# A change to a kernel

A Trainium2 kernel in raw Bass. Each change is traced through the code before it is run; then its result is given, and at the end why.

## The inputs

From the reference program:

~~~python
D_MODEL = 1024
BATCH = 1
SEQ = 1024
DEPTH = 2
CHUNK = 64
N_EVEN = (DEPTH + 1) // 2
N_ODD = DEPTH // 2
A_HEADS = 8
A_KV_HEADS = 2
A_HEAD_DIM = 64
A_WINDOW = 128
A_WIN_CHUNKS = A_WINDOW // CHUNK
ROPE_THETA = 10000.0
B_HEADS = 4
B_HEAD_DIM = 128
B_CONV = 4
NORM_EPS = 1e-6
C_WIDTH = D_MODEL
C_HEADS = 4
C_BLOCK = C_WIDTH // C_HEADS
C_CONV = 4
C_EXP = 8.0
N_GROUPS = 4
EXPERTS_PER_GROUP = 8
N_EXPERTS = N_GROUPS * EXPERTS_PER_GROUP
TOP_K_INNER = 2
D_EXPERT = 512
MOE_BLOCK = 128
DN_ALPHA = (2.0 * DEPTH) ** 0.25
DN_BETA = (8.0 * DEPTH) ** -0.25
LN_EPS = 1e-5
A_Q = A_HEADS * A_HEAD_DIM
A_KV = A_KV_HEADS * A_HEAD_DIM
B_W = B_HEADS * B_HEAD_DIM
HYB_IN = A_Q + 2 * A_KV + 4 * B_W + 2 * B_HEADS
HYB_MIX = A_Q + B_W
HYB_SPLITS = [A_Q, A_Q + A_KV, A_Q + 2 * A_KV, A_Q + 2 * A_KV + 3 * B_W,
              A_Q + 2 * A_KV + 4 * B_W, A_Q + 2 * A_KV + 4 * B_W + B_HEADS]
kernel_name = "hybrid_swa_deltanet_rglru_hmoe"
F32 = jnp.float32
~~~

The reference program's inputs, by name, type and shape:

~~~text
x: float32 [1, 1024, 1024]
positions: int32 [1, 1024]
hyb_w_in: float32 [1, 1024, 2824]
hyb_sinks: float32 [1, 8]
hyb_conv_w: float32 [1, 4, 1536]
hyb_a_log: float32 [1, 4]
hyb_dt_bias: float32 [1, 4]
hyb_norm_g: float32 [1, 128]
hyb_w_out: float32 [1, 1024, 1024]
rec_w_in: float32 [1, 1024, 2048]
rec_conv_w: float32 [1, 4, 1024]
rec_conv_b: float32 [1, 1024]
rec_w_a: float32 [1, 4, 256, 256]
rec_b_a: float32 [1, 1024]
rec_w_x: float32 [1, 4, 256, 256]
rec_b_x: float32 [1, 1024]
rec_lambda: float32 [1, 1024]
rec_w_out: float32 [1, 1024, 1024]
moe_rg_w: float32 [2, 1024, 4]
moe_rg_b: float32 [2, 4]
moe_re_w: float32 [2, 1024, 32]
moe_re_b: float32 [2, 32]
moe_w_gate: float32 [2, 32, 1024, 512]
moe_w_up: float32 [2, 32, 1024, 512]
moe_w_down: float32 [2, 32, 512, 1024]
ln_g: float32 [2, 2, 1024]
ln_b: float32 [2, 2, 1024]
~~~

## The kernel

This version passes the check below. Parts that the changes do not touch are left out, as marked.

~~~python
from contextlib import ExitStack
import numpy as np
import concourse.bass as bass
from concourse import mybir
from concourse.alu_op_type import AluOpType as ALU
ACT = mybir.ActivationFunctionType
F32 = mybir.dt.float32
F32R = mybir.dt.float32r
I32 = mybir.dt.int32
AX = mybir.AxisListType.X
P = 128
SEQ = 1024
D = 1024
NT = SEQ // P
KC = D // P
HALF = 512
A_HEADS, A_KV, A_HD = 8, 2, 64
B_HEADS = 4
CONV = 4
# ... lines 20 to 23 left out
EXPERTS = GROUPS * PER_GROUP
ROUTES = GROUPS + EXPERTS
F = 512
FC = F // P
OVERFLOW = 16
BLOCKS = EXPERTS + OVERFLOW
TABLE = BLOCKS + 2
# ... lines 31 to 38 stand in the diff
def ahead(n, kinds):
    return sum(kind in kinds for kind in KIND[:n])
C_ID, C_UTRI, C_USTRICT, C_ONES = 0, P, 2 * P, 3 * P
C_AMASK = 4 * P
# ... lines 43 to 48 left out
R_SINK, R_ALOG, R_DT, R_NORM = 0, 8, 12, 16
R_ROUTE = 16 + P
N_ROW = R_ROUTE + 2 * ROUTES
# ... lines 52 to 70 left out
    def __init__(self, eng, sem, base=0):
        self.eng, self.sem, self.base, self.n = eng, sem, base, 0
    def link(self, ins):
        self.n += 1
        ins.then_inc(self.sem, 1)
        self.eng.wait_ge(self.sem, self.base + self.n)
def program(nc, a, out):
    ctx = ExitStack()
    with ctx:
        def sb(name, shape, dt=F32, scope=ctx):
            return scope.enter_context(nc.sbuf_tensor(name, shape, dt))
        def sb_both(name, shape, scope=ctx):
            with ExitStack() as passing:
                plain = sb(name, shape, scope=passing)
            return plain, sb(name + "_r", shape, F32R, scope=scope)
        stage_sems = []
        def sem(name):
            stage_sems.append(nc.alloc_semaphore(name))
            return stage_sems[-1]
# ... lines 90 to 94 left out
        y_dram = nc.dram_tensor("expert_rows", (2 * SEQ, D), F32, kind="Internal").ap()
        ps = ctx.enter_context(nc.psum_tensor("ps", [P, 8, HALF], F32))
        h, h_r = sb_both("h", [P, NT, D])
        hT, hT_r = sb_both("hT", [P, KC, SEQ])
        cst = sb("cst", [P, N_CONST])
        rows = sb("rows", [P, N_ROW])
# ... lines 101 to 104 left out
        m = Machine(nc, a, sb, sb_both, sem, ps, h, h_r, hT, hT_r, cst, rows, gates, src_idx, dst_idx, ctl, h_dram, y_dram)
# ... lines 106 to 111 left out
        w_ch = tuple(nc.alloc_sbuf_tensor_at(x, [P, 2, KC, P], dt, offset=place) for x, dt in (("rw_ch", F32), ("rw_ch_r", F32R)))
        for layer in range(2):
            y = (hT, None, hT_r, None)
            if layer == 1:
                place = (nc.sbuf_usable_end - 4 * KC * SEQ) // 64 * 64
                gate = nc.alloc_sbuf_tensor_at("gelu", [P, KC, SEQ], F32, offset=place)
# ... lines 118 to 121 left out
            with experts:
                raw = sb(f"raw{layer}", [P, EARLY, PIECE], scope=experts)
# ... lines 124 to 128 left out
class Machine:
    def __init__(self, nc, a, sb, sb_both, sem, ps, h, h_r, hT, hT_r, cst, rows, gates, src_idx, dst_idx, ctl, h_dram, y_dram):
        self.nc, self.a, self.sb, self.sem = nc, a, sb, sem
        self.sb_both, self.h_r, self.hT_r = sb_both, h_r, hT_r
        self.ps, self.h, self.hT, self.cst, self.rows = ps, h, hT, cst, rows
        self.gates, self.src_idx, self.dst_idx, self.ctl = gates, src_idx, dst_idx, ctl
        self.h_dram, self.y_dram = h_dram, y_dram
    def c(self, at, n=P):
        return self.cst[:, at:at + n]
# ... lines 138 to 148 left out
def hybrid(m, w_out):
    nc, a, sb, sem = m.nc, m.a, m.sb, m.sem
    at_dram = nc.dram_tensor("key_products", (NT, B_HEADS, P // SUB, SUB, SUB), F32, kind="Internal").ap()
    bt_dram = nc.dram_tensor("beta_rows", (NT * B_HEADS, P), F32, kind="Internal").ap()
# ... lines 153 to 159 stand in the diff
        g_raw = sb("g_raw", [P, NT, B_HEADS], scope=scope)
        Gc = sb("Gc", [P, NT, B_HEADS], scope=scope)
        glast = sb("glast", [P, NT, B_HEADS], scope=scope)
        attnT = m.hT[:, 4:8, :]
        kbg, kg = (m.h[:, 4 * k:4 * k + 4, :].rearrange("p a (b h w) -> p (a b) h w", b=2, h=B_HEADS) for k in range(2))
# ... lines 165 to 168 left out
        with inner:
            qT = sb("qT", [P, 4, SEQ], scope=inner)
            kT = sb("kT", [P, SEQ], scope=inner)
            v_tok = sb("v_tok", [P, NT, P], scope=inner)
            project(m, qT, kT, v_tok, z, bkq, bkq_r, vb, vb_r, beta, g_raw)
            inverse = Inverse(m, inner, at_dram, bt_dram, t_dram, s_sys, s_inv)
            delta_keys(m, bkq, kbg, kg, attnT, beta, g_raw, Gc, glast, at_dram, bt_dram, s_sys, joins, inverse)
            attention(m, qT, kT, v_tok, inverse, joins)
        delta_net(m, z, bkq, vb, kbg, kg, attnT, beta, glast, joins, w_out)
def project(m, qT, kT, v_tok, z, bkq, bkq_r, vb, vb_r, beta, g_raw):
    nc, a, sb, sem, ps, hT = m.nc, m.a, m.sb, m.sem, m.ps, m.hT
# ... lines 180 to 190 stand in the diff
        x_lo = m.hT_r
        w_hi_first = vb_r[:, 0:4].rearrange("p t i f -> p (t i f)").rearrange("p (j c w) -> p j c w", j=2, w=P)
        w_hi_later = m.h_r[:, 0:2, :].rearrange("p j (c w) -> p j c w", w=P)
        LATER = LAST_ROTARY + 4
        w_hi = lambda n: (w_hi_first if n < LATER else w_hi_later)[:, n % 2]
        cos, sin, pos = m.h[:, 0, :], m.h[:, 1, :], m.h[:, 2, :].bitcast(I32)
        raw = sb("raw", [P, 2, CONV - 1 + SEQ], scope=scope)
# ... lines 198 to 217 stand in the diff
        PI = float(np.float32(3.1415925))
        with nc.Block() as block:
            @block.sync
            def _(sp):
                sp.dma_start(w_vs[:], a["w_vs"]).then_inc(s_wv, 16)
# ... lines 223 to 373 stand in the diff
            def _(v):
                steps = Steps(v, s_dve)
                steps.link(v.memset(eps[:], NORM_EPS))
                v.memset(raw[:, :, 0:CONV - 1], 0.0).then_inc(zero, 1)
                for q in range(4):
                    cols = slice(2 * q * P, 2 * (q + 1) * P)
                    v.wait_ge(proj, 2 * q + 2)
# ... lines 381 to 390 stand in the diff
                steps.link(v.tensor_scalar(angle, sin, m.c(C_INV, 1), None, ALU.mult))
                two_pi = 2.0 * np.pi
                p1 = 6.28125
                p2 = float(np.float32(np.round((two_pi - p1) * 2 ** 20) / 2 ** 20))
                p3 = float(np.float32(two_pi - p1 - p2))
                magic = float(1.5 * 2 ** 23)
                for k, dst in enumerate((sin, cos)):
# ... lines 398 to 406 left out
                    if k:
                        last.then_inc(ang, 1)
                    else:
                        steps.link(last)
                v.wait_ge(evac, NT)
                x = soft[:, 0, :]
                dt_row = m.rows[:, None, R_DT:R_DT + 4].to_broadcast([P, NT, 4])
# ... lines 414 to 458 stand in the diff
                        for k in range(1, CONV):
                            ins = v.scalar_tensor_tensor(acc, raw[:, n % 2, k:k + SEQ], conv_w[:, i, k:k + 1], acc,
                                                         ALU.mult, ALU.add)
# ... lines 462 to 475 stand in the diff
    C = P // 2
    with scope:
        s = sb("scores", [P, 3, A_HEADS, P], scope=scope)
        pT = sb("pT", [P, 2, A_HEADS, P], scope=scope)
# ... lines 480 to 482 left out
        turned, p_out, mixed, y_done = (sem(f"att_{x}") for x in ("p_turned", "p_out", "pv_done", "y_done"))
        s_dve, s_v, before = sem("att_dve"), sem("att_v_back"), sem("att_v_zero")
        sunk, shared, spread, share_out = (sem(f"att_{x}") for x in ("sunk", "shared", "spread", "share_out"))
        share = sb("att_share", [P, 2, HALF], scope=scope)
        sink, below = m.rows[:, R_SINK:R_SINK + 8], mx[:, 0, 4, :]
        raw = lambda t: ps[:, 2 * (t % 2):2 * (t % 2) + 2, :].rearrange("p b (h w) -> p (b h) w", w=P)
        with nc.Block() as block:
            @block.sync
            def _(sp):
                sp.dma_start(v_back[C:, :, :], v_tok[0:C, :, :]).then_inc(s_v, 16)
                sp.dma_start(v_back[0:C, 1:, :], v_tok[C:, 0:NT - 1, :]).then_inc(s_v, 16)
                inverse.load(sp)
                sp.wait_ge(joins.zero, 3)
# ... lines 496 to 509 left out
            def _(pe):
# ... lines 511 to 534 left out
                def shares(t):
# ... lines 536 to 543 left out
                    mm.then_inc(spread, 1)
                def values(t):
# ... lines 546 to 549 left out
                    if t:
                        pe.wait_ge(y_done, t)
# ... lines 552 to 635 left out
SUB = 32
def delta_keys(m, bkq, kbg, kg, attnT, beta, g_raw, Gc, glast, at_dram, bt_dram, s_sys, joins, inverse):
    nc, sb, sem, ps = m.nc, m.sb, m.sem, m.ps
    scope = ExitStack()
    H = B_HEADS
# ... lines 641 to 647 left out
        summed, gc_out, bg_exp, bg_out, b_turned, bt_out = (sem(f"dk_{x}") for x in
            ("summed", "gc", "bg_exp", "bg", "b_turned", "bt"))
# ... lines 650 to 652 left out
        bank = lambda b: ps[:, b, :].rearrange("p (h w) -> p h w", w=P)
        col = lambda x: x[:, :, None].to_broadcast([P, H, P])
        span = lambda t: slice(t * P, (t + 1) * P)
# ... lines 656 to 763 left out
        sb, sem = m.sb, m.sem
# ... lines 765 to 789 left out
        rows, cols = SUB - 1 - j, j + 1
# ... lines 791 to 810 left out
        self.bkq, self.t_dram, self.s_inv = bkq, t_dram, s_inv
        self.zero = m.sem("dn_zero")
# ... lines 813 to 825 left out
def delta_net(m, z, bkq, vb, kbg, kg, attnT, beta, glast, joins, w_out):
    nc, sb, sem, ps, hT = m.nc, m.sb, m.sem, m.ps, m.hT
    scope = ExitStack()
    H = B_HEADS
    PAIRS = NT // 2
    with scope:
        def tile(name, k=2):
            return sb(name, [P, k, H, P], scope=scope)
        C = P // 2
# ... lines 835 to 843 left out
        ms = sb("ms", [P, 2, H], scope=scope)
        eps = sb("dn_eps", [P, 1], scope=scope)
        norm_g = sb("dn_norm_g", [P, 1], scope=scope)
        bank = lambda b: ps[:, b, :].rearrange("p (h w) -> p h w", w=P)
        head = lambda b, hd: ps[:, b, hd * P:(hd + 1) * P]
        col = lambda x: x[:, :, None].to_broadcast([P, H, P])
        span = lambda t: slice(t * P, (t + 1) * P)
        XB, TB = (lambda t: 2 * (t % 2)), (lambda t: 2 * (t % 2) + 1)
        KV, OB, YB = 4, (lambda t: 5 + t % 2), 7
# ... lines 853 to 859 left out
        y_out, y_turned, y_done = (sem(f"dn_{x}") for x in ("y", "y_turned", "y_done"))
        def stages(p):
            return ((2 * p, 2 * p + 1) if p < PAIRS else (), (2 * p - 2, 2 * p - 1) if p else ())
        with nc.Block() as block:
# ... lines 864 to 873 left out
            def _(pe):
# ... lines 875 to 919 left out
                def write_state(t):
# ... lines 921 to 925 left out
                    if t >= 2:
                        pe.wait_ge(y_out, t - 1)
# ... lines 928 to 931 left out
                def turn_y(t):
                    pe.wait_ge(y_out, t + 1)
                    if t:
                        pe.wait_ge(y_done, t)
# ... lines 936 to 961 left out
            def _(v):
# ... lines 963 to 967 left out
                def scale(t, mm, rows, dst, done):
                    v.wait_ge(mm, t + 1)
                    by_row = beta[rows, t, :, None].to_broadcast([rows.stop - rows.start, H, C])
                    v.tensor_tensor(dst[rows, t % 2], parts(XB(t), rows), by_row, ALU.mult).then_inc(done, 1)
# ... lines 972 to 981 left out
                def values(t):
                    j = t % 2
                    v.wait_ge(p1_mm, t + 1)
                    v.tensor_tensor(v_new[:, j], u[:, j], bank(KV), ALU.subtract).then_inc(v_out, 1)
# ... lines 986 to 993 left out
                    ins.then_inc(s_out, 1)
                def finish(t):
                    j = t % 2
                    v.wait_ge(rms_out, t + 1)
# ... lines 998 to 1005 stand in the diff
                        scale(t, x5_mm, slice(0, P), X5, x5_out)
                    for t in use[:1]:
# ... lines 1008 to 1013 stand in the diff
                        scale(t, x6_mm, LOWER, X6, x6_out)
                    for t in use[1:]:
                        values(t)
                    for t in join:
                        join_last(t)
                    for t in use[1:]:
# ... lines 1020 to 1025 stand in the diff
                act.wait_ge(s_norm, 16)
                def copy_uw(t):
                    j = t % 2
                    act.wait_ge(uw_mm, t + 1)
                    if t >= 2:
                        act.wait_ge(v_out, t - 1)
                    act.activation(wT[:, j], bank(XB(t)), ACT.Copy)
                    act.activation(u[:, j], bank(TB(t)), ACT.Copy).then_inc(uw_out, 1)
                def rms(t):
                    j = t % 2
                    act.wait_ge(o_mm, t + 1)
                    if t >= 2:
                        act.wait_ge(y_out, t - 1)
# ... lines 1039 to 1042 left out
                    act.activation(ms[:, j], ms[:, j], ACT.Sqrt, scale=1.0 / P, bias=eps[:, 0:1]).then_inc(rms_out, 1)
                def copy_y(t):
                    act.wait_ge(y_turned, t + 1)
                    act.activation(hT[:, 4:8, span(t)], bank(YB), ACT.Copy, scale=norm_g[:, 0:1]).then_inc(y_done, 1)
# ... lines 1047 to 1054 left out
def recurrent(m, gate, gate_r, w_first):
    nc, a, sb, sem, ps, hT = m.nc, m.a, m.sb, m.sem, m.ps, m.hT
    scope = ExitStack()
    with scope:
        w_ch, w_lo = w_first
        w_hi = sb("rw_hi", [P, 2, KC, P], F32R, scope=scope)
        x_hi = sb("rx_hi", [P, KC, SEQ], F32R, scope=scope)
        x_lo = m.hT_r
# ... lines 1063 to 1071 left out
        raw = gate[:, 5:KC, :].rearrange("p c s -> p (c s)")[:, 0:2 * (CONV - 1 + SEQ)].rearrange("p (j s) -> p j s", j=2)
        s_vec, s_ax, s_w = sem("vec_in"), sem("ax_in"), [sem(f"rw_in{j}") for j in range(2)]
        proj, evac, conv, zero = sem("r_proj"), sem("r_evac"), sem("r_conv"), sem("r_zero")
        s_dve, ax_mm, ax_out, decays, scanned = sem("r_dve"), sem("ax_mm"), sem("ax_out"), sem("r_decays"), sem("scanned")
        x_taken, x_split, w_taken, w_split = (sem(x) for x in ("rx_taken", "rx_split", "rw_taken", "rw_split"))
        lam_in, lam_exp, rate_out, rooted, prepared = (sem(x) for x in ("lam_in", "lam_exp", "rate_out", "rooted", "prepared"))
# ... lines 1078 to 1082 left out
        with nc.Block() as block:
# ... lines 1084 to 1089 left out
            def _(sp):
                sp.dma_start(vec[:], a["rec_vec"]).then_inc(s_vec, 16)
                for n in range(2, N):
                    sp.wait_ge(proj, n - 1)
                    sp.dma_start(w_ch[:, n % 2], a["rec_w_ch"][n]).then_inc(s_w[n % 2], 16)
# ... lines 1095 to 1103 left out
            def _(pe):
                def project_chunk(n):
                    j = n % 2
                    pe.wait_ge(w_split, n + 1)
                    if n >= 2:
                        pe.wait_ge(evac, n - 1)
# ... lines 1110 to 1201 left out
                def split_w(n):
                    v.wait_ge(w_taken, n + 1)
                    take_low(v, w_lo[:, n % 2], w_ch[:, n % 2], w_hi[:, n % 2]).then_inc(w_split, 1)
# ... lines 1205 to 1275 left out
def three(pe, out, lhs, rhs, start, stop):
    pe.matmul(out, lhs[0], rhs[0], start=start, stop=False)
    pe.matmul(out, lhs[0], rhs[1], start=False, stop=False)
    return pe.matmul(out, lhs[1], rhs[0], start=False, stop=stop)
def take_low(v, low, whole, high):
    return v.tensor_tensor(low, whole, high.bitcast(F32), ALU.subtract)
# ... lines 1282 to 1286 left out
        self.varied, self.rooted, self.scaled, self.normed, self.gained, self.ready = (
            m.sem(f"{name}_{x}") for x in ("varied", "rooted", "scaled", "normed", "gained", "ready"))
# ... lines 1289 to 1305 left out
        act.activation(x, x, ACT.Identity, scale=st[:, 15:16], bias=st[:, 16:17]).then_inc(self.normed, 1)
# ... lines 1307 to 1314 left out
        sb = lambda x, shape: m.sb(f"{x}_rt{layer}", shape, scope=scope)
# ... lines 1316 to 1320 left out
        self.one = sb("one", [P, 2, NT, EXPERTS])
        self.seen = sb("seen", [P, 3, EXPERTS])
def mix_and_route(m, layer, raw, landed, y, route, half_there):
    nc, a, sb, sem, ps, h, hT, cst = m.nc, m.a, m.sb, m.sem, m.ps, m.h, m.hT, m.cst
    scope = ExitStack()
    n_ = lambda x: f"{x}_o{layer}"
    with scope:
        w_out, w_lo = half_there if half_there else m.sb_both(n_("w_out"), [P, KC, D], scope=scope)
        there = KC // 2 if half_there else 0
        w_hi = sb(n_("w_out_hi"), [P, KC, D], F32R, scope=scope)
# ... lines 1331 to 1340 left out
        both = sb(n_("both"), [P, NT, EXPERTS], scope=scope)
# ... lines 1342 to 1345 left out
        s_w = [sem(n_(f"w_in{n}")) for n in range(KC)]
        y_taken, y_split, w_taken, w_split = (sem(n_(x)) for x in ("y_taken", "y_split", "w_taken", "w_split"))
        proj, summed, varied, rooted, scaled = (sem(n_(x)) for x in ("proj", "summed", "varied", "rooted", "scaled"))
# ... lines 1349 to 1357 left out
        span = lambda t: slice(t * P, (t + 1) * P)
# ... lines 1359 to 1363 left out
        BATCHES = [slice(0, 4), slice(4, 7), slice(7, 8)]
# ... lines 1365 to 1638 left out
        src, steps = w.rearrange("e (p c) f -> p (e c) f", c=KC), KC // 2
    else:
        src, steps = w.rearrange("e (c p) f -> p (e c) f", c=FC), FC // 2
    at = (k % 2) * steps
    sp.dma_start(dst.rearrange("p (c f) -> p c f", c=steps), src[:, at:at + steps, :]).then_inc(landed, 16)
class Overflow:
    def __init__(self, m, layer, route, scope):
        sb = lambda x, shape: m.sb(f"{x}_ov{layer}", shape, scope=scope)
        sem = lambda x: m.sem(f"{x}_ov{layer}")
# ... lines 1648 to 1678 left out
        self.steps = steps = Steps(v, self.s_dve)
        m, rt, ov, link = self.m, self.route, self.ov, steps.link
# ... lines 1681 to 1692 left out
        NK, link = 2 * NT, self.steps.link
        one = self.route.one[:].rearrange("p x t e -> p (x t) e")
# ... lines 1695 to 1697 left out
        link = self.steps.link
# ... lines 1699 to 1709 left out
    def assign(self, v):
        m, link = self.m, self.steps.link
        NK, NB = 2 * NT, self.NB
# ... lines 1713 to 1720 left out
        m, link, NB, ids, cnt = self.m, self.steps.link, self.NB, self.ids, self.cnt
# ... lines 1722 to 1732 left out
        val, none, row = m.ps[:, 5, 0:NB], self.tab[:, 0, :], self.tab[:, 1, :]
# ... lines 1734 to 1740 left out
    def gate(self, v):
        link, gates, vd = self.steps.link, self.m.gates, self.vd
        v.wait_ge(self.exp_out, 1)
        link(v.tensor_reduce(gates[:, 1, :], self.g4[:], AX, ALU.add))
        link(v.tensor_scalar(vd[:, 1, :], vd[:, 0, :], 1.0, None, ALU.add))
        link(v.tensor_tensor(vd[:, 1, :], gates[:, 1, :], vd[:, 1, :], ALU.mult))
        link(v.reciprocal(gates[:, 0, :], vd[:, 1, :]))
        link(v.tensor_tensor(gates[:, 1, :], gates[:, 0, :], vd[:, 0, :], ALU.mult))
def expert_blocks(m, layer, raw, landed, route, out, w_next):
    nc, a, sb, sem, ps, cst, hT = m.nc, m.a, m.sb, m.sem, m.ps, m.cst, m.hT
    scope = ExitStack()
# ... lines 1752 to 1755 left out
        more = sb(n_("raw_more"), [P, RAW - EARLY - 1, PIECE], scope=scope)
        w_hi = sb(n_("w_hi"), [P, SPLIT, PIECE], F32R, scope=scope)
        w_lo = sb(n_("w_lo"), [P, SPLIT, PIECE], F32R, scope=scope)
        with ExitStack() as passing:
            ln_c = sb(n_("ln_c"), [P, 2, D], scope=passing)
        x_hi = sb(n_("x_hi"), [P, 2, KC, P], F32R, scope=scope)
        x_lo = sb(n_("x_lo"), [P, 2, KC, P], F32R, scope=scope)
# ... lines 1763 to 1773 left out
        x_turned, x_high, x_split, silu, hid_out, h_turned, h_high, h_split, y_out, y_free = (sem(n_(q)) for q in
            ("x_turned", "x_high", "x_split", "silu", "hid_out", "h_turned", "h_high", "h_split", "y_out", "y_free"))
# ... lines 1776 to 2025 left out
def combine(m, layer, out, w_next, scope, y, ln, rows_there):
    nc, a, sb, sem, ps, h, hT = m.nc, m.a, m.sb, m.sem, m.ps, m.h, m.hT
# ... lines 2028 to 2035 left out
    s_ln, spread, mixed, summed, varied, rooted, scaled, normed, high_normed = (sem(n_(x)) for x in
# ... lines 2037 to 2040 left out
    span = lambda t: slice(t * P, (t + 1) * P)
# ... lines 2042 to 2048 left out
    def transfer(sp):
        sp.wait_ge(rows_there, 1)
        rows = m.y_dram.rearrange("(k t p) d -> t k p d", k=2, p=P)
# ... lines 2052 to 2099 left out
    def normalise(v):
        steps = Steps(v, s_dve)
        link = steps.link
        link(v.memset(eps[:], LN_EPS))
        for t in range(NT):
            for k in range(2):
                ins = v.tensor_scalar(diag[:, t, k, :], m.c(C_ID), m.gates[:, k, t:t + 1], None, ALU.mult)
            ins.then_inc(spread, 1)
        def gain(t, cols=slice(0, D)):
# ... lines 2109 to 2113 left out
        for t in range(NT):
            st = stats[:, t % 2]
            for hf in range(2):
                x = h[:, t, half(hf)]
                v.wait_ge(mixed, 2 * t + hf + 1)
                v.scalar_tensor_tensor(x, x, ALPHA, ps[:, 2 * (t % 2) + hf, :], ALU.mult, ALU.add).then_inc(summed, 1)
                v.wait_ge(summed, 2 * t + hf + 1)
# ... lines 2121 to 2128 left out
            v.wait_ge(rooted, t + 1)
# ... lines 2130 to 2147 left out
    def root_and_evict(act):
# ... lines 2149 to 2156 left out
        for t in range(NT):
            st = stats[:, t % 2]
            act.wait_ge(varied, t + 1)
            act.activation(st[:, 14:15], st[:, 13:14], ACT.Sqrt, bias=eps[:, 0:1]).then_inc(rooted, 1)
# ... lines 2161 to 2169 left out
def lay_out(x, positions, hyb_w_in, hyb_sinks, hyb_conv_w, hyb_a_log, hyb_dt_bias, hyb_norm_g,
            hyb_w_out, rec_w_in, rec_conv_w, rec_conv_b, rec_w_a, rec_b_a, rec_w_x, rec_b_x,
            rec_lambda, rec_w_out, moe_rg_w, moe_rg_b, moe_re_w, moe_re_b, moe_w_gate, moe_w_up,
            moe_w_down, ln_g, ln_b):
    def by_row(w):
        return w.reshape(P, KC, w.shape[-1])
    def tiles(w):
# ... lines 2177 to 2183 stand in the diff
        "x": x[0],
        "xT": by_row(x[0].T),
        "positions": positions[0],
# ... lines 2187 to 2195 stand in the diff
        "rec_vec": np.stack([cols(v) for v in (*rec_conv_w[0], rec_conv_b[0], rec_b_a[0], rec_b_x[0], rec_lambda[0])], axis=1),
        "w_ax": np.stack([rec_w_a[0], rec_w_x[0]]).reshape(2, 4, 2, P, 2 * P).transpose(3, 0, 1, 2, 4),
        "w_route": np.concatenate([moe_rg_w, moe_re_w], axis=2).reshape(2, KC, P, ROUTES).transpose(0, 2, 1, 3),
        "moe_w_gate": moe_w_gate,
# ... lines 2200 to 2217 left out
~~~

## The check

Each version is built for the chip and then run in the instruction-level simulator with its race detector on. The run must end, and the outputs must be finite and agree with the reference within bounds. A version can fail by a data race, a semaphore race, a deadlock, NaN or inf, wrong values, a read of memory that it has not written, or a refusal by the build. The simulator fills memory that was never written with NaN and refuses most reads of bytes that still belong to an earlier tile. The race detector takes semaphore waits and drains, with what follows from them, as order. Queue order serves between TensorE's matmuls and transposes, except in the row-tile case below; on another engine it does not order a compute instruction's write after an earlier compute instruction's read, whatever the distance. It also counts as data races, when nothing orders them, two engines on one PSUM bank and 32-partition quadrant, reads included; two matmuls from different row tiles of one tiling mode into one bank and quadrant; and two Pool instructions in which different Q7 cores both read or both write the same 16 partitions, the cores being counted from each operand's start partition. A wait on an engine's compute instruction covers its earlier compute instructions. Most reads of SBUF or PSUM bytes last written under another tensor's name are refused, padding included.

## Change 1, to the kernel above

~~~diff
--- before.py
+++ after.py
@@ -31,8 +31,8 @@
 NOBODY = 1 << 20
 PIECE = 2048
 RAW, EARLY, SPLIT = 6, 3, 4
-ORDER = [("r", 0), ("q", 0), ("r", 1), ("q", 1), ("r", 2), ("q", 2), ("r", 3), ("r", 4), ("q", 3),
-         ("k", 0), ("v", 0), ("k", 1), ("v", 1), ("k", 2), ("v", 2), ("k", 3), ("v", 3)]
+ORDER = [("z", 0), ("z", 1), ("r", 0), ("q", 0), ("r", 1), ("q", 1), ("r", 2), ("q", 2), ("r", 3), ("r", 4), ("q", 3),
+         ("k", 0), ("k", 1), ("k", 2), ("k", 3), ("v", 0), ("v", 1), ("v", 2), ("v", 3), ("z", 2), ("z", 3)]
 N_CH = len(ORDER)
 KIND = [kind for kind, _ in ORDER]
 LAST_ROTARY = max(n for n in range(N_CH) if KIND[n] == "r")
@@ -153,7 +153,7 @@
     t_dram = nc.dram_tensor("inverses", (2, NT, B_HEADS, P // SUB, SUB, SUB), F32, kind="Internal").ap()
     scope = ExitStack()
     with scope:
-        z = sb("z", [P, NT, HALF], scope=scope)
+        z = sb("z", [P, B_HEADS, SEQ], scope=scope)
         bkq, bkq_r = m.sb_both("bkq", [P, 2, B_HEADS, SEQ], scope=scope)
         vb, vb_r = m.sb_both("vb", [P, NT, B_HEADS, P], scope=scope)
         beta = sb("beta", [P, NT, B_HEADS], scope=scope)
@@ -180,11 +180,9 @@
     scope = ExitStack()
     with scope:
         w_vs = sb("w_vs", [P, KC, P + 8], scope=scope)
-        w_z, w_z_lo = m.sb_both("w_z", [P, KC, HALF], scope=scope)
-        w_z_hi = bkq_r[:, 0, :, :].rearrange("p h (a w) -> p (h a) w", w=HALF)
+        work = sb("work", [P, 4, SEQ], scope=scope)
         w_ch, w_lo = m.sb_both("w_ch", [P, 2, KC, P], scope=scope)
         x_rest = sb("x_rest", [P, 3, SEQ], F32R, scope=scope)
-        ones = sb("ones", [P, P], F32R, scope=scope)
         conv_w = sb("conv_w", [P, 12, CONV], scope=scope)
         x_hi_parts = [(slice(0, 5), m.h_r[:, 3:8, :]), (slice(5, KC), x_rest)]
         x_hi = [m.h_r[:, 3 + c, :] for c in range(5)] + [x_rest[:, c, :] for c in range(3)]
@@ -198,20 +196,19 @@
         small = sb("small", [P, NT, 8], scope=scope)
         eps = sb("eps", [P, 1], scope=scope)
         soft = sb("soft", [P, 6, NT * B_HEADS], scope=scope)
-        acc = w_z[:, 0:2, :].rearrange("p a b -> p (a b)")
-        sq = w_z[:, 2:6, :].rearrange("p (s a) b -> p s (a b)", s=2)
-        tmp = w_z[:, 6:8, :].rearrange("p a b -> p (a b)")
-        sq_hi = m.h_r[:, 2, :]
-        sq_lo = w_z_lo[:, 2:6, :].rearrange("p (s a) b -> p s (a b)", s=2)
+        acc, sq, tmp = work[:, 0, :], work[:, 1:3, :], work[:, 3, :]
+        QUARTER = SEQ // 4
+        norm = m.h[:, 2, 0:2 * QUARTER].rearrange("p (j f) -> p j f", j=2)
+        row = lambda q: slice(SUB * q, SUB * q + 1)
+        group = lambda q: slice(SUB * q, SUB * (q + 1))
+        quarter = lambda q: slice(QUARTER * q, QUARTER * (q + 1))
+        finished = lambda n: ahead(n, "rqkv")
         s_in, s_wv = sem("const_in"), sem("wv_in")
-        s_wz = [sem(f"wz_in{k}") for k in range(2)]
         s_rot = [sem(f"rotated{j}") for j in range(2)]
-        z_taken, z_split, ones_out, sq_taken, sq_split = (sem(x) for x in
-            ("z_taken", "z_split", "ones_out", "sq_taken", "sq_split"))
         s_x = [sem(f"x_in{q}") for q in range(4)]
         s_w = [sem(f"w_ch_in{j}") for j in range(2)]
         proj, evac, post, fin = sem("projected"), sem("evacuated"), sem("posted"), sem("finished")
-        conv, silu = sem("convolved"), sem("activated")
+        conv, silu, inverted, spread = sem("convolved"), sem("activated"), sem("inverted"), sem("norm_spread")
         s_dve, s_act, rooted = sem("proj_dve"), sem("proj_act"), sem("proj_rooted")
         x_taken, x_split, w_taken, w_split = (sem(x) for x in ("x_taken", "x_split", "w_taken", "w_split"))
         ang, trig, soft_in, soft_out, zero = sem("angle"), sem("trig"), sem("soft_in"), sem("soft_out"), sem("padded")
@@ -223,151 +220,137 @@
                 for q in range(4):
                     cols = slice(2 * q * P, 2 * (q + 1) * P)
                     sp.dma_start(hT[:, :, cols], a["xT"][:, :, cols]).then_inc(s_x[q], 16)
-                for k in range(2):
-                    sp.dma_start(w_z[:, 4 * k:4 * k + 4, :], a["w_z"][:, 4 * k:4 * k + 4, :]).then_inc(s_wz[k], 16)
+                for n in range(2):
+                    sp.dma_start(w_ch[:, n], a["w_ch"][n]).then_inc(s_w[n], 16)
                 sp.dma_start(m.cst[:], a["cst"]).then_inc(s_in, 16)
                 sp.dma_start(m.rows[:], a["rows"].partition_broadcast(P)).then_inc(s_in, 16)
                 sp.dma_start(pos, a["positions"].partition_broadcast(P)).then_inc(s_in, 16)
                 sp.dma_start(conv_w[:], a["conv_w"]).then_inc(s_in, 16)
                 def turn_halves(n):
-                    sp.wait_ge(evac, 2 * NT + n + 1)
-                    if n >= 2:
-                        sp.wait_ge(fin, n - 1)
+                    sp.wait_ge(evac, NT + n + 1)
+                    if finished(n - 1):
+                        sp.wait_ge(fin, finished(n - 1))
                     for b in range(4):
                         to, of = SUB * b, SUB * (b ^ 1)
                         sp.dma_start(sq[to:to + SUB, n % 2, :], raw[of:of + SUB, n % 2, CONV - 1:]).then_inc(s_rot[n % 2], 16)
-                for n in range(N_CH):
-                    if n >= 2:
-                        sp.wait_ge(proj, 2 * NT + n - 1)
+                for n in range(2, N_CH):
+                    sp.wait_ge(proj, NT + n - 1)
                     sp.dma_start(w_ch[:, n % 2], a["w_ch"][n]).then_inc(s_w[n % 2], 16)
-                    if n >= 2 and KIND[n - 2] == "r":
+                    if KIND[n - 2] == "r":
                         turn_halves(n - 2)
             @block.tensor
             def _(pe):
                 pe.wait_ge(s_wv, 16)
-                for g in range(2 * NT):
-                    t = g % NT
-                    cols = slice(t * P, (t + 1) * P)
+                for t in range(NT):
                     if t % 2 == 0:
-                        if g < NT:
-                            pe.wait_ge(s_x[t // 2], 16)
-                        else:
-                            pe.wait_ge(x_split, t + 2)
-                    if g >= 4:
-                        pe.wait_ge(evac, g - 3)
+                        pe.wait_ge(s_x[t // 2], 16)
+                    if t >= 4:
+                        pe.wait_ge(evac, t - 3)
                     for c in range(KC):
-                        if g == NT:
-                            pe.wait_ge(z_split, c + 1)
-                        if g < NT:
-                            mm = pe.matmul(ps[:, g % 4, 0:P + 8], hT[:, c, cols], w_vs[:, c, :], start=(c == 0), stop=(c == KC - 1))
-                        else:
-                            mm = three(pe, ps[:, g % 4, :], (x_hi[c][:, cols], x_lo[:, c, cols]),
-                                       (w_z_hi[:, c, :], w_z_lo[:, c, :]), c == 0, c == KC - 1)
+                        mm = pe.matmul(ps[:, t % 4, 0:P + 8], hT[:, c, t * P:(t + 1) * P], w_vs[:, c, :],
+                                       start=(c == 0), stop=(c == KC - 1))
                     mm.then_inc(proj, 1)
                 def main(n):
                     pe.wait_ge(w_split, n + 1)
-                    pe.wait_ge(evac, 2 * NT if n < 2 else 2 * NT + n - 1)
-                    for c in range(KC):
-                        for u in range(2):
-                            cols = slice(u * HALF, (u + 1) * HALF)
-                            mm = three(pe, ps[:, 2 * (n % 2) + u, :], (w_hi(n)[:, c, :], w_lo[:, n % 2, c, :]),
-                                       (x_hi[c][:, cols], x_lo[:, c, cols]), c == 0, c == KC - 1)
+                    pe.wait_ge(evac, NT if n < 2 else NT + n - 1)
+                    for c, u in ([(c, u) for c in range(KC) for u in range(2)] if n else
+                                 [(c, u) for u in range(2) for c in range(KC)]):
+                        cols = slice(u * HALF, (u + 1) * HALF)
+                        if n == 0 and c == 0:
+                            pe.wait_ge(x_split, 4 * u + 4)
+                        mm = three(pe, ps[:, 2 * (n % 2) + u, :], (w_hi(n)[:, c, :], w_lo[:, n % 2, c, :]),
+                                   (x_hi[c][:, cols], x_lo[:, c, cols]), c == 0, c == KC - 1)
                     mm.then_inc(proj, 1)
                 def after(n):
-                    if KIND[n] in "qk":
-                        if ahead(n, "qk") == 0:
-                            pe.wait_ge(s_in, 64)
-                            pe.wait_ge(ones_out, 1)
-                        pe.wait_ge(sq_split, ahead(n, "qk") + 1)
-                    else:
-                        pe.wait_ge(silu, ahead(n, "qkv") + 1)
-                    if n >= 2:
-                        pe.wait_ge(fin, n - 1)
+                    pe.wait_ge(silu, ahead(n, "qkv") + 1)
+                    if finished(n - 1):
+                        pe.wait_ge(fin, finished(n - 1))
                     b = 4 + 2 * (n % 2)
                     if KIND[n] in "qk":
-                        for u in range(2):
-                            cols = slice(u * HALF, (u + 1) * HALF)
-                            pe.matmul(ps[:, b + u, :], ones[:], sq_hi[:, cols], start=True, stop=False)
-                            mm = pe.matmul(ps[:, b + u, :], ones[:], sq_lo[:, n % 2, cols], start=False, stop=True)
+                        for q in range(4):
+                            mm = pe.matmul(ps[group(q), b, 0:QUARTER], m.c(C_ONES, SUB), sq[:, n % 2, quarter(q)],
+                                           start=True, stop=True)
                     else:
                         for t in range(NT):
                             mm = pe.transpose(ps[:, b + t // 4, (t % 4) * P:(t % 4 + 1) * P],
                                               sq[:, n % 2, t * P:(t + 1) * P], m.c(C_ID))
                     mm.then_inc(post, 1)
+                def spread_norm(n):
+                    pe.wait_ge(inverted, ahead(n, "qk") + 1)
+                    for odd in range(2):
+                        if odd:
+                            pe.wait_ge(spread, 4 * ahead(n, "qk") + 2)
+                        for q in (odd, 2 + odd):
+                            pe.matmul(ps[:, 4 + 2 * (n % 2) + q // 2, odd * QUARTER:(odd + 1) * QUARTER], m.c(C_ONES)[row(q), :],
+                                      norm[row(q), n % 2, :], start=True, stop=True).then_inc(spread, 1)
                 for n in range(N_CH):
                     main(n)
-                    if n and KIND[n - 1] != "r":
+                    if n >= 2 and KIND[n - 2] in "qk":
+                        spread_norm(n - 2)
+                    if n and KIND[n - 1] in "qkv":
                         after(n - 1)
-                after(N_CH - 1)
             @block.scalar
             def _(act):
                 steps = Steps(act, s_act)
                 def take_w(n):
                     act.wait_ge(s_w[n % 2], 16 * (n // 2 + 1))
                     if n >= LATER:
-                        act.wait_ge(fin, LAST_ROTARY + 1)
+                        act.wait_ge(fin, finished(LAST_ROTARY + 1))
                     act.activation(w_hi(n), w_ch[:, n % 2], ACT.Copy).then_inc(w_taken, 1)
-                for g in range(2 * NT):
-                    t = g % NT
-                    if g < NT and g % 2 == 0:
-                        q = g // 2
+                for t in range(NT):
+                    if t % 2 == 0:
+                        q = t // 2
                         cols = slice(2 * q * P, 2 * (q + 1) * P)
                         act.wait_ge(s_x[q], 16)
                         for chunks, high in x_hi_parts:
                             act.activation(high[:, :, cols], hT[:, chunks, cols], ACT.Copy).then_inc(x_taken, 1)
-                    if g == NT - 2:
-                        for c in range(KC):
-                            act.wait_ge(s_wz[c // 4], 16)
-                            act.activation(w_z_hi[:, c, :], w_z[:, c, :], ACT.Copy).then_inc(z_taken, 1)
-                    if g == NT:
+                    if t == NT - 2:
                         take_w(0)
                         take_w(1)
-                    act.wait_ge(proj, g + 1)
-                    if g < NT:
-                        steps.link(act.activation(v_tok[:, t, :], ps[:, g % 4, 0:P], ACT.Copy))
-                        act.activation(small[:, t, :], ps[:, g % 4, P:P + 8], ACT.Copy).then_inc(evac, 1)
-                    else:
-                        act.activation(z[:, t, :], ps[:, g % 4, :], ACT.Silu).then_inc(evac, 1)
-                act.wait_ge(ang, 1)
-                act.activation(sin, sin, ACT.Sin).then_inc(trig, 1)
-                act.activation(cos, cos, ACT.Sin).then_inc(trig, 1)
+                    act.wait_ge(proj, t + 1)
+                    steps.link(act.activation(v_tok[:, t, :], ps[:, t % 4, 0:P], ACT.Copy))
+                    act.activation(small[:, t, :], ps[:, t % 4, P:P + 8], ACT.Copy).then_inc(evac, 1)
                 act.wait_ge(evac, NT)
                 act.activation(beta[:], small[:, :, 0:4], ACT.Sigmoid).then_inc(soft_out, 1)
-                act.wait_ge(soft_in, 1)
-                act.activation(soft[:, 1, :], soft[:, 1, :], ACT.Exp, scale=-1.0).then_inc(soft_out, 1)
-                act.wait_ge(s_in, 64)
-                act.activation(soft[:, 5, 0:4], m.rows[:, R_ALOG:R_ALOG + 4], ACT.Exp).then_inc(soft_out, 1)
-                act.activation(ones[:], m.c(C_ONES), ACT.Copy).then_inc(ones_out, 1)
-                act.wait_ge(zero, 1)
+                def tables():
+                    act.wait_ge(ang, 1)
+                    act.activation(sin, sin, ACT.Sin).then_inc(trig, 1)
+                    act.activation(cos, cos, ACT.Sin).then_inc(trig, 1)
+                    act.wait_ge(soft_in, 1)
+                    act.activation(soft[:, 1, :], soft[:, 1, :], ACT.Exp, scale=-1.0).then_inc(soft_out, 1)
+                    act.wait_ge(s_in, 64)
+                    act.activation(soft[:, 5, 0:4], m.rows[:, R_ALOG:R_ALOG + 4], ACT.Exp).then_inc(soft_out, 1)
+                    act.wait_ge(zero, 1)
                 def root(n):
                     act.wait_ge(post, ahead(n, "qkv") + 1)
-                    act.wait_ge(fin, n)
-                    act.activation(tmp.rearrange("p (u f) -> p u f", u=2), ps[:, 4 + 2 * (n % 2):6 + 2 * (n % 2), :],
+                    if finished(n - 1):
+                        act.wait_ge(fin, finished(n - 1))
+                    act.activation(norm[:, n % 2, :], ps[:, 4 + 2 * (n % 2), 0:QUARTER],
                                    ACT.Sqrt, bias=eps[:, 0:1]).then_inc(rooted, 1)
                 for n in range(N_CH):
-                    act.wait_ge(proj, 2 * NT + n + 1)
-                    if n >= 2 and KIND[n - 2] == "r":
-                        act.wait_ge(fin, n - 1)
-                    elif n >= 2:
-                        act.wait_ge(conv, ahead(n - 2, "qkv") + 1)
-                    act.activation(raw[:, n % 2, CONV - 1:].rearrange("p (u f) -> p u f", u=2),
-                                   ps[:, 2 * (n % 2):2 * (n % 2) + 2, :], ACT.Copy).then_inc(evac, 1)
+                    kind, i = ORDER[n]
+                    act.wait_ge(proj, NT + n + 1)
+                    out = ps[:, 2 * (n % 2):2 * (n % 2) + 2, :]
+                    if kind == "z":
+                        act.activation(z[:, i, :].rearrange("p (u f) -> p u f", u=2), out, ACT.Silu).then_inc(evac, 1)
+                    else:
+                        if n >= 2 and KIND[n - 2] == "r":
+                            act.wait_ge(fin, finished(n - 1))
+                        elif n >= 2 and KIND[n - 2] != "z":
+                            act.wait_ge(conv, ahead(n - 2, "qkv") + 1)
+                        act.activation(raw[:, n % 2, CONV - 1:].rearrange("p (u f) -> p u f", u=2), out, ACT.Copy).then_inc(evac, 1)
                     if n and KIND[n - 1] in "qk":
                         root(n - 1)
                     if n + 2 < N_CH:
                         take_w(n + 2)
-                    kind, i = ORDER[n]
-                    if kind != "r":
+                    if n == 0:
+                        tables()
+                    if kind in "qkv":
                         act.wait_ge(conv, ahead(n, "qkv") + 1)
                         if kind != "v":
                             kq = int(kind == "q")
                             steps.link(act.activation(bkq[:, kq, i, :], acc, ACT.Silu))
                             act.activation(sq[:, n % 2, :], bkq[:, kq, i, :], ACT.Square).then_inc(silu, 1)
-                            act.wait_ge(silu, ahead(n, "qkv") + 1)
-                            summed = [b for b in range(n) if KIND[b] in "qk"]
-                            if summed:
-                                act.wait_ge(post, ahead(summed[-1], "qkv") + 1)
-                            act.activation(sq_hi, sq[:, n % 2, :], ACT.Copy).then_inc(sq_taken, 1)
                         else:
                             act.activation(sq[:, n % 2, :], acc, ACT.Silu).then_inc(silu, 1)
             @block.vector
@@ -381,10 +364,11 @@
                     for k, (chunks, high) in enumerate(x_hi_parts):
                         v.wait_ge(x_taken, 2 * q + k + 1)
                         take_low(v, x_lo[:, chunks, cols], hT[:, chunks, cols], high[:, :, cols]).then_inc(x_split, 1)
-                    if q == 2:
-                        for c in range(KC):
-                            v.wait_ge(z_taken, c + 1)
-                            take_low(v, w_z_lo[:, c, :], w_z[:, c, :], w_z_hi[:, c, :]).then_inc(z_split, 1)
+                def split_w(n):
+                    v.wait_ge(w_taken, n + 1)
+                    take_low(v, w_lo[:, n % 2], w_ch[:, n % 2], w_hi(n)).then_inc(w_split, 1)
+                split_w(0)
+                split_w(1)
                 v.wait_ge(s_in, 64)
                 turns, angle = raw[:, 0, CONV - 1:], raw[:, 1, CONV - 1:]
                 steps.link(v.tensor_copy(sin, pos))
@@ -414,45 +398,44 @@
                 steps.link(v.tensor_tensor(x.rearrange("p (t f) -> p t f", f=4), small[:, :, 4:8], dt_row, ALU.add))
                 steps.link(v.tensor_scalar(soft[:, 2, :], x, -1.0, None, ALU.mult))
                 v.tensor_tensor(soft[:, 1, :], x, soft[:, 2, :], ALU.max).then_inc(soft_in, 1)
-                def split_w(n):
-                    v.wait_ge(w_taken, n + 1)
-                    take_low(v, w_lo[:, n % 2], w_ch[:, n % 2], w_hi(n)).then_inc(w_split, 1)
-                split_w(0)
-                split_w(1)
+                split_w(2)
                 v.wait_ge(soft_out, 3)
                 log1p_steps(v, steps, soft[:, 1, :], soft[:, 1, :], soft[:, 2, :], soft[:, 3, :], soft[:, 4, :])
                 steps.link(v.scalar_tensor_tensor(x, x, 0.0, soft[:, 1, :], ALU.max, ALU.add))
                 rate = soft[:, 5:6, 0:4].to_broadcast([P, NT, 4])
                 steps.link(v.tensor_tensor(g_raw[:], x.rearrange("p (t f) -> p t f", f=4), rate, ALU.mult))
                 steps.link(v.tensor_scalar(g_raw[:], g_raw[:], -1.0, None, ALU.mult))
-                v.wait_ge(evac, 2 * NT)
                 v.wait_ge(trig, 2)
                 def finish_tile(n):
                     kind, i = ORDER[n]
+                    both = ps[:, 4 + 2 * (n % 2):6 + 2 * (n % 2), :]
                     if kind == "r":
                         v.wait_ge(s_rot[n % 2], 64 * (1 + sum(KIND[b] == "r" for b in range(n % 2, n, 2))))
-                    else:
-                        v.wait_ge(post, ahead(n, "qkv") + 1)
-                    both = ps[:, 4 + 2 * (n % 2):6 + 2 * (n % 2), :]
-                    if kind == "r":
                         dst = qT[:, i, :] if i < 4 else kT[:]
                         steps.link(v.tensor_tensor(dst, raw[:, n % 2, CONV - 1:], cos, ALU.mult))
                         steps.link(v.tensor_tensor(tmp, sq[:, n % 2, :], sin, ALU.mult))
                         v.tensor_tensor(dst, dst, tmp, ALU.add).then_inc(fin, 1)
-                    elif kind != "v":
-                        kq = int(kind == "q")
-                        v.wait_ge(rooted, ahead(n, "qk") + 1)
-                        steps.link(v.reciprocal(tmp, tmp))
-                        v.scalar_tensor_tensor(bkq[:, kq, i, :], tmp, P ** -0.5 if kq else 1.0, bkq[:, kq, i, :],
-                                               ALU.mult, ALU.mult).then_inc(fin, 1)
                     else:
+                        v.wait_ge(post, ahead(n, "qkv") + 1)
                         v.tensor_tensor(vb[:, :, i, :], both.rearrange("p u (t f) -> p (u t) f", f=P),
                                         beta[:, :, i:i + 1].to_broadcast([P, NT, P]), ALU.mult).then_inc(fin, 1)
+                def invert_norm(n):
+                    v.wait_ge(rooted, ahead(n, "qk") + 1)
+                    v.reciprocal(norm[:, n % 2, :], norm[:, n % 2, :]).then_inc(inverted, 1)
+                def divide(n):
+                    kind, i = ORDER[n]
+                    kq = int(kind == "q")
+                    dst = bkq[:, kq, i, :].rearrange("p (u f) -> p u f", u=2)
+                    v.wait_ge(spread, 4 * (ahead(n, "qk") + 1))
+                    v.scalar_tensor_tensor(dst, ps[:, 4 + 2 * (n % 2):6 + 2 * (n % 2), :], P ** -0.5 if kq else 1.0, dst,
+                                           ALU.mult, ALU.mult).then_inc(fin, 1)
                 for n in range(N_CH):
                     kind, i = ORDER[n]
-                    if kind != "r":
+                    if n >= 2 and KIND[n - 2] in "qk":
+                        divide(n - 2)
+                    if kind in "qkv":
                         i += 4 * "qkv".index(kind)
-                        v.wait_ge(evac, 2 * NT + n + 1)
+                        v.wait_ge(evac, NT + n + 1)
                         if ahead(n, "qkv"):
                             v.wait_ge(silu, ahead(n, "qkv"))
                         steps.link(v.tensor_scalar(acc, raw[:, n % 2, 0:SEQ], conv_w[:, i, 0:1], None, ALU.mult))
@@ -462,14 +445,12 @@
                             if k < CONV - 1:
                                 steps.link(ins)
                         ins.then_inc(conv, 1)
-                    if n + 2 < N_CH:
+                    if 0 < n < N_CH - 2:
                         split_w(n + 2)
-                    if n:
+                    if n and KIND[n - 1] in "rv":
                         finish_tile(n - 1)
-                    if kind in "qk":
-                        v.wait_ge(sq_taken, ahead(n, "qk") + 1)
-                        take_low(v, sq_lo[:, n % 2, :], sq[:, n % 2, :], sq_hi).then_inc(sq_split, 1)
-                finish_tile(N_CH - 1)
+                    if n and KIND[n - 1] in "qk":
+                        invert_norm(n - 1)
 def attention(m, qT, kT, v_tok, inverse, joins):
     nc, sb, sem, ps, hT = m.nc, m.sb, m.sem, m.ps, m.hT
     scope = ExitStack()
@@ -998,8 +979,11 @@
                     if t >= 2:
                         v.wait_ge(y_turned, t - 1)
                     steps.link(v.reciprocal(ms[:, j], ms[:, j]))
-                    steps.link(v.tensor_tensor(o[:, j], bank(OB(t)), col(ms[:, j]), ALU.mult))
-                    v.tensor_tensor(o[:, j], o[:, j], z[:, t, :].rearrange("p (h w) -> p h w", w=P), ALU.mult).then_inc(y_out, 1)
+                    v.tensor_tensor(o[:, j], bank(OB(t)), col(ms[:, j]), ALU.mult).then_inc(y_out, 1)
+                def gate(t):
+                    v.wait_ge(y_done, t + 1)
+                    y = hT[:, 4:8, span(t)]
+                    v.tensor_tensor(y, y, z[:, :, span(t)], ALU.mult)
                 for p in range(PAIRS + 1):
                     join, use = stages(p)
                     for t in join:
@@ -1008,6 +992,9 @@
                         values(t)
                     for t in join:
                         join_first(t)
+                    if p >= 2:
+                        for t in stages(p - 1)[1]:
+                            gate(t)
                     for t in use[:1]:
                         next_state(t)
                     for t in join:
@@ -1020,6 +1007,8 @@
                         next_state(t)
                     for t in use:
                         finish(t)
+                for t in stages(PAIRS)[1]:
+                    gate(t)
             @block.scalar
             def _(act):
                 act.wait_ge(zeroed, 1)
@@ -2177,7 +2166,7 @@
         return by_row(w).reshape(P, KC, -1, P).transpose(2, 0, 1, 3)
     w = hyb_w_in[0]
     q = w[:, 0:512].reshape(D, 2, 4, A_HD).transpose(0, 2, 1, 3).reshape(D, 512)
-    ch = np.concatenate([q, w[:, 512:640], w[:, 768:2304]], axis=1)
+    ch = np.concatenate([q, w[:, 512:640], w[:, 768:2816]], axis=1)
     cols = lambda v: v.reshape(KC, P).T
     rec = rec_w_in[0]
     out = {
@@ -2187,9 +2176,8 @@
         "cst": constants(),
         "rows": np.concatenate([hyb_sinks[0], hyb_a_log[0], hyb_dt_bias[0], hyb_norm_g[0],
                                 moe_rg_b[0], moe_re_b[0], moe_rg_b[1], moe_re_b[1]]),
-        "w_ch": tiles(ch)[[{"r": 0, "q": 5, "k": 9, "v": 13}[kind] + i for kind, i in ORDER]],
+        "w_ch": tiles(ch)[[{"r": 0, "q": 5, "k": 9, "v": 13, "z": 17}[kind] + i for kind, i in ORDER]],
         "w_vs": by_row(np.concatenate([w[:, 640:768], w[:, 2816:2824]], axis=1)),
-        "w_z": by_row(w[:, 2304:2816]),
         "conv_w": hyb_conv_w[0].T.reshape(12, P, CONV).transpose(1, 0, 2),
         "w_out": np.stack([hyb_w_out[0], rec_w_out[0]]).reshape(2, KC, P, D).transpose(0, 2, 1, 3),
         "rec_w_ch": tiles(np.concatenate([rec[:, D:], rec[:, :D]], axis=1)),
~~~

### Trace

1. Hunks in order.
 - ORDER: four z tiles added, 21 in all. z0, z1 are 0 and 1; r sits at 2, 4, 6, 8, 9; q at 3, 5, 7, 10; k at 11-14; v at 15-18; z2, z3 at 19 and 20.
 - z: [P, NT, HALF] becomes [P, B_HEADS, SEQ].
 - project buffers: w_z and `ones` go. `work` holds acc, sq and tmp. `norm` is h row 2, columns 0:512. Semaphores `inverted` and `spread` are new.
 - SP: w_ch 0 and 1 load early.
 - PE: the wide z projection goes. Column sums use 32 output columns per quarter, then K=1 spreads.
 - ACT: `tables()` moves into n=0, and z tiles take Silu.
 - DVE: `invert_norm` and `divide` replace the old tail.
 - delta_net: z gating moves to `gate(t)`, on hT. Host: w_ch gains the z columns.

2. Sizes and host layout. z was 8*512 = 4096 words and is now 4*1024 = 4096. `work` is 4096 words, like w_z. `ones` is gone, so space does not grow. `ch` holds 512+128+2048 columns = 21 tiles, and z starts at 5+12 = 17, which is column 2304. All match.

3. Start of project. Do the token matmuls still read hT before x_lo overwrites the same bytes? DVE keeps `v.wait_ge(proj, 2*q+2)` before each quarter's take_low. main(0) runs u outermost: `x_split` 4 covers quarters 0 and 1, and 8 covers all. Banks 0-3 are free at `evac` NT. take_w(0) and take_w(1) wait for s_w, whose DMAs are issued without any wait. Closed.

4. ACT n=0 takes proj 9, writes z[:, 0, :], runs take_w(2) (DMA 2 waits proj 9), then tables(). Does tables() block DVE? DVE does split 0 and 1, the angles (ang), soft_in, then split_w(2), whose w_taken 3 came before tables(). It then waits soft_out 3, which needs only ang and soft_in. No cycle. The loop splits n+2 for n = 1..18, so tiles 3..20: none missing, none doubled.

5. raw reuse. The angles live in raw slots 0 and 1. The first ACT write to raw is n=2, after `act.wait_ge(ang, 1)`. Tiles 2 and 3 follow z tiles and wait for nothing else, which is enough. At n=4, tile 2 is r: fin finished(3)=1 covers its rotation DMA too. At n=5, tile 3 is q: conv 1 covers the DVE reads.

6. fin order. DVE iteration n runs divide(n-2), then finish_tile(n-1) for r or v. Iteration 5 finishes tiles 3 then 4; iteration 9 finishes 7 then 8; iteration 12 finishes 10; iteration 16 finishes 14 then 15. The order follows tile order, so finished(n-1) means that tile n-2 is complete. take_w(13) waits finished(10)=8, which is tile 9, the last reader of cos and sin. That closes the overwrite of h_r rows 0 and 1. Tile 12 is the last whose weights lie in vb_r; vb is first written for tile 15.

7. sq slots. Tile 17 writes sq[1], which PE read in after(15). ACT waited for main(17), which PE issues after after(15), and a wait covers earlier instructions. For a q predecessor, root(n-2) waited post. turn_halves(n) waits until tile n-2 is finished. acc is rewritten only after `silu`. tmp is rewritten after a link that covers its last read.

8. Removed waits: PE's s_in 64 and ones_out before reading cst. after(3) waits silu 1, from ACT, which passed `act.wait_ge(s_in, 64)` in tables(). DVE's evac 2*NT guarded acc on w_z bytes, which no longer applies. eps is reached through conv, silu and post.

9. Sum of squares. Each quarter writes ps[32q:32q+32, b, 0:256], K=128, in four separate quadrants. root reads [P, 256] of bank b after post. norm row 32q holds quarter q. The norm slot's previous readers, the spreads of n-2, are covered by fin. pos was read in the same bytes long before, with conv in between. The tensor name is h throughout.

10. Row tiles in spread_norm are the risky spot. odd=0 issues q=0 to bank b and q=2 to bank b+1. Then `pe.wait_ge(spread, 4*ahead+2)`, then q=1 to bank b and q=3 to b+1. The Trainium skill's PSUM page says that different row tiles may not use one bank at once; the wait separates them. The second start=True clears bits, not data, so the first half survives. Only two increments can bring the count to 4a+2. Bank b was last read by root, covered by inverted; bank b+1 by divide(n-2), covered by after(n)'s fin wait.

11. divide waits 4(a+1) and reads one PSUM operand and one SBUF operand, both [P, 2, 512]. Quarter q lands at bank q//2, offset (q%2)*256, its own columns. after(n+2) waits fin for n before touching these banks.

12. Deadlock round for a middle n. PE: main(n) needs split n, made in DVE iteration n-2. spread_norm(n-2) needs inverted, DVE iteration n-1, which needs root(n-2), ACT iteration n-1, which needs after(n-2), PE iteration n-1. after(n-1) needs silu(n-1) and tile n-3, divided in DVE iteration n-1 from spread_norm(n-3), PE iteration n-1. Everything points backward. The last q or k tile is 14, divided at 16; tile 18 finishes at 19; PE needs no tail.

13. delta_net. z has channels on partitions and head in the middle, matching hT[:, 4:8, span(t)] after copy_y; a per-partition norm_g scale commutes with the gate. y_out now follows the only PSUM read and the o write. The ms and o reuse waits still hold. gate covers (0,1), (2,3), (4,5) at p=2, 3, 4 and (6,7) at the end. gate waits y_done, so reading ACT's write is ordered.

14. Could gate at mid-p stall? It needs turn_y and copy_y of the previous pair, whose y_out came at the end of DVE iteration p-1. The PE and ACT loop bodies that place turn_y and copy_y are left out. A cycle needs those calls to sit behind next_state of the same p; the printed lines show no such thing. The last gate raises no semaphore, and its result in hT is read only past the Block's end; the printed lines show no reader of that result inside the Block.

15. Weighing: no fault follows from the printed lines. The riskiest new access is the K=1 spreads from different row tiles into one bank, closed by `pe.wait_ge(spread, 4 * ahead(n, "qk") + 2)`. The residue is the unseen placement of copy_y against gate. The forecast is a pass.

Verdict before the run: it passes the check (chance of passing: 82 in 100).

### Result

The version passed the check. It also gave the right result on a Trainium2 chip.

## Why change 1 passed

A near version failed with a data race:

~~~text
PsumBankConflict: PSUM bank conflict (core 0): PE WRITE(ps) and the earlier PE WRITE(ps) both use PSUM bank 6, partitions 0-31, and nothing orders them: the earlier instruction is PE instruction #357 and engine PE is only synchronized with PE instructions through #308. PSUM collision: two Tensor Engine matmuls from different row tiles (stationary operands at SBUF partitions 0 and 32, tiling mode 32x128) write the same PSUM bank quadrant (partitions 0-127 and 0-127) without ordering. The PE array runs different row tiles of one tiling mode concurrently; on trn2 this is NRT error 1004 (PSUM_COLLISION) at 4 or more fp32 columns per matmul and silently wrong sums at 1-2 columns.
[cut]
~~~

From that version to this one:

~~~diff
--- before.py
+++ after.py
@@ -278,9 +278,10 @@
                 def spread_norm(n):
                     pe.wait_ge(inverted, ahead(n, "qk") + 1)
-                    for q in range(4):
-                        at = (q % 2) * QUARTER
-                        mm = pe.matmul(ps[:, 4 + 2 * (n % 2) + q // 2, at:at + QUARTER], m.c(C_ONES)[row(q), :],
-                                       norm[row(q), n % 2, :], start=True, stop=True)
-                    mm.then_inc(spread, 1)
+                    for odd in range(2):
+                        if odd:
+                            pe.wait_ge(spread, 4 * ahead(n, "qk") + 2)
+                        for q in (odd, 2 + odd):
+                            pe.matmul(ps[:, 4 + 2 * (n % 2) + q // 2, odd * QUARTER:(odd + 1) * QUARTER], m.c(C_ONES)[row(q), :],
+                                      norm[row(q), n % 2, :], start=True, stop=True).then_inc(spread, 1)
                 for n in range(N_CH):
                     main(n)
@@ -426,5 +427,5 @@
                     kq = int(kind == "q")
                     dst = bkq[:, kq, i, :].rearrange("p (u f) -> p u f", u=2)
-                    v.wait_ge(spread, ahead(n, "qk") + 1)
+                    v.wait_ge(spread, 4 * (ahead(n, "qk") + 1))
                     v.scalar_tensor_tensor(dst, ps[:, 4 + 2 * (n % 2):6 + 2 * (n % 2), :], P ** -0.5 if kq else 1.0, dst,
                                            ALU.mult, ALU.mult).then_inc(fin, 1)
~~~

The place most easily broken is `spread_norm`. Each of its matmuls takes a stationary operand of one partition, `m.c(C_ONES)[row(q), :]`, at partition 0, 32, 64 or 96. Quarters 0 and 1 write the two column halves of one bank on all 128 partitions, and quarters 2 and 3 do the same in the next bank.

The near version issued all four without a wait. Its message reports stationary operands at partitions 0 and 32, tiling mode 32x128, both writing bank 6. Bank 6 is `4 + 2 * (n % 2)` for odd n, so the pair is likely q=0 and q=1 of the first q tile, n=3. Queue order does not serve between matmuls from different row tiles of one tiling mode that write one PSUM bank and quadrant; that rule is in the check and the message, and the Trainium skill's page on PSUM agrees.

The passing version issues q=0 and q=2, which go to different banks, each with `.then_inc(spread, 1)`. It then holds q=1 and q=3 behind `pe.wait_ge(spread, 4 * ahead(n, "qk") + 2)`. For n=3 that is 2. `divide` waits for `4 * (ahead(n, "qk") + 1)`, here 4, so all four writes precede its read. The near version on a chip: not run; at 256 columns per matmul the message predicts error 1004.

The trace in hindsight. The forecast was right. Step 10 decided it: it picked the same-bank row-tile pair and the `spread` wait that the near version lacked. Step 4 is false where it says soft_out 3 "needs only ang and soft_in": `tables()` also runs `act.wait_ge(s_in, 64)` before the third increment, and the first follows `act.wait_ge(evac, NT)`. DVE had passed both waits already, so no cycle follows. Step 14 rested on left-out lines for where `turn_y` and `copy_y` are called; the passing run settles that doubt about deadlock and ordering for the simulator, and the chip run gave the right result.

To carry over. When a change adds matmuls whose stationary operands start at different 32-partition row tiles, check each pair of one tiling mode that writes one PSUM bank and quadrant for a completion wait or an explicit drain between them, even at disjoint columns, and recount every wait on that semaphore.
